# A change to a kernel

A Trainium2 kernel in raw Bass. Each change is traced through the code before it is run; then its result is given, and at the end why.

## The inputs

From the reference program:

~~~python
D_MODEL = 1024
BATCH = 1
SEQ = 512
DEPTH = 1
CHUNK = 64
D_MIX = D_MODEL
HEAD_DIM = 64
D_RWKV = D_MIX // 2
D_SB = D_MIX - D_RWKV
H_RWKV = D_RWKV // HEAD_DIM
H_SB = D_SB // HEAD_DIM
DECAY_LORA = 64
ICLR_LORA = 64
GATE_LORA = 128
VRES_LORA = 32
C_RWKV = 3 * D_RWKV + DECAY_LORA + ICLR_LORA + GATE_LORA
C_IN = C_RWKV + 3 * D_SB
SB_BLOCK = 128
N_EXPERTS = 32
TOP_K = 4
D_FF_EXPERT = D_MODEL
SWIGLU_ALPHA = 1.702
SWIGLU_LIMIT = 7.0
MOE_BLOCK = 128
NORM_EPS = 1e-6
GN_EPS = 1e-5 * HEAD_DIM
L2_EPS = 1e-12
CONV_WIDTH_A = D_MODEL // 2
CONV_K = 3
N_HEADS = 8
N_KV_GROUPS = 2
HEADS_PER_GROUP = N_HEADS // N_KV_GROUPS
ATTN_WIDTH = N_HEADS * HEAD_DIM
KV_WIDTH = N_KV_GROUPS * HEAD_DIM
CMP_BLOCK = 32
CMP_STRIDE = 16
SEL_BLOCK = 64
N_SEL = 16
WINDOW = 512
Q_BLOCK = 128
N_NSA_BRANCH = 3
ROPE_THETA = 10000.0
D_FF = 2816
N_MERGE = 2
EPS = 1e-6
NEG = -1e30
FORCE = 1e9
IN_COLS = sum(SPLIT_SIZES)
_drawn_inputs = setup_inputs
def setup_inputs(seed=0):
    out = dict(first_inputs(seed))
    for name, value in second_inputs(seed + 1).items():
        if name != "x":
            out[name + "_2"] = value
    return out
def setup_inputs(seed=0):
    import zlib
    import numpy as np
    out = dict(_drawn_inputs(seed))
    spreads = {}
    factors = {'norm1_g': 4.444,
     'decay_up': 2.854,
     'iclr_a0': 3.349,
     'k_k': 15.176,
     'lnx_w': 29.619,
     'lnx_b': 28.436,
     'q_norm_g': 6.024,
     'k_norm_g': 8.0,
     'sb_out_g': 18.217,
     'router_b': 15.018,
     'exp_b1': 8.0,
     'exp_b2': 25.41,
     'norm1_g_2': 3.165,
     'q_norm_g_2': 34.812,
     'k_norm_g_2': 34.208,
     'cmp_k_pe_2': 23.743,
     'cmp_v_pe_2': 33.072,
     'norm2_g_2': 15.36,
     'ffn_conv_b_2': 22.551,
     'norm2_g': 4.672}
    for name, (base, spread) in spreads.items():
        noise = np.random.default_rng([zlib.crc32(name.encode()), seed]).standard_normal(out[name].shape)
        drawn = base * np.exp(spread * noise) if base else spread * noise
        out[name] = jnp.asarray(drawn.astype(out[name].dtype))
    for name, factor in factors.items():
        out[name] = (out[name] * factor).astype(out[name].dtype)
    return out
~~~

## The kernel

This version passes the check below. Parts that the changes do not touch are left out, as marked.

~~~python
from contextlib import ExitStack
import numpy as np
import concourse.bass as bass
from concourse import mybir
ALU = mybir.AluOpType
ACT = mybir.ActivationFunctionType
AX = mybir.AxisListType
F32 = mybir.dt.float32
I32 = mybir.dt.int32
U32 = mybir.dt.uint32
BF16 = mybir.dt.bfloat16
P = 128
T = 512
D = 1024
KD = D // P
NT = T // P
HD = 64
NH = 8
EXPERTS = 32
TOP_K = 4
# ... lines 21 to 27 left out
TURN = float(2 * np.pi)
TURN_PARTS = (6.28125, float(np.float32(0.0019350051879882812)), float(np.float32(2 * np.pi - 6.28125 - 0.0019350051879882812)))
ROUNDER = 1.5 * 2.0 ** 23
PI_LOW = 3.1415925
DECAY_K = float(np.exp(-0.5))
# ... lines 33 to 36 left out
MAX_CHUNK = 4096
SLOTS = 6
QT4 = 4
SG = 32
GROUPS = 3
CAP = GROUPS * SG
MAX_PASS = -(-T // CAP)
# ... lines 44 to 59 left out
def constants():
# ... lines 61 to 64 left out
    row, col = i[:, None], i[None, :]
    put("ident", row == col)
    put("head_ones", row // HD == col // HD)
    put("ones", 1.0)
    put("neg_tri", -1.0 * (row >= col))
    put("neg_ones", -1.0)
    put("strict", row < col)
    put("incl", row <= col)
    put("incl_too", row <= col)
    put("sb_mask", np.where(row < col, 0.0, NEG))
    r64, c64 = row % HD, i[None, :HD]
# ... lines 76 to 80 left out
    put("hsel", np.concatenate([2 * n + row // HD == i[None, :16] for n in range(HEAD_TILES)], 1))
    put("iota", col)
    put("causal", np.where(col <= row, 0.0, NEG))
    end = np.arange(32) * CMP_STRIDE + CMP_BLOCK - 1
    ok = np.stack([end[None, :] <= (row + P * q) for q in range(4)], 1)
# ... lines 86 to 89 left out
    put("token", QT4 * np.concatenate([np.concatenate([i[:, None], np.full((P, 1), t * P)], 1) for t in range(NT)], 1))
    put("quarter", row // SG)
# ... lines 92 to 99 left out
class Plan:
    def __init__(self, keys, fixed):
        self.at = {k: i for i, k in enumerate(keys)}
# ... lines 103 to 149 left out
    before = [[("gu", KF - 5, 3)] * 2, [("gu", KF - 3, 3)] * 2, [("fd", 0, 7), ("fd", 0, 3)], [("fd", 1, 7), ("fd", 1, 3)]]
# ... lines 151 to 156 left out
def loop_fills():
    ends, total = [], 0
    for key in LOOP_FILLS:
        total += 4 if key[0] == "mg" else KD
        ends.append(total)
    out, done = [], 0
    for p in range(PAIRS):
        done += loop_steps(p)
        out.append([k for k, e in zip(LOOP_FILLS, ends) if done - loop_steps(p) < e <= done])
    assert done == total
    return out
def program(nc, a, out):
    loads = chunk_plan()
    slot_of = {c: s for c, s, _ in loads}
    load_of = {c: 1 + sum(slot_of[d] == slot_of[c] for d, _, _ in loads[:n]) for n, (c, _, _) in enumerate(loads)}
# ... lines 172 to 181 left out
    for t, key in enumerate([("ac", 2), ("ac", 3), ("ax", 0), ("ax", 1)]):
# ... lines 183 to 187 left out
    fixed = {key: 6 + i % 2 for i, key in enumerate([("ac", 2), ("ac", 3), ("ax", 0), ("ax", 1), ("ax", 2)] + LOOP_FILLS)}
# ... lines 189 to 205 left out
    with ExitStack() as ctx:
        def sb(name, shape, dt=F32):
            return ctx.enter_context(nc.sbuf_tensor(name, shape, dt))
        def sem(name):
            return ctx.enter_context(nc.semaphore(name))
        ring = sb("ring", [P, SLOTS * MAX_CHUNK])
# ... lines 212 to 215 left out
        arena = sb("arena", [P, 32 * T])
# ... lines 217 to 220 left out
        small = sb("small", [P, 132])
# ... lines 222 to 228 left out
        def A(i, n=1):
            return arena[:, i * T:(i + n) * T]
        def R(i, n=1):
# ... lines 232 to 236 left out
        tables_in, x_in, up_in = (sem(n) for n in ("tables_in", "x_in", "up_in"))
        slot_in = [sem(f"slot_in{s}") for s in range(SLOTS)]
        wo_in, moe_in = sem("wo_in"), sem("moe_in")
        ada_used = sem("ada_used")
        evac = [sem(f"evac{i}") for i in range(8)]
        filled = sem("filled")
        sq_ready, ss_done, rs_ready, h_ready = (sem(n) for n in ("sq_ready", "ss_done", "rs_ready", "h_ready"))
        tables_act, tables_dve, mod_mm, z_scaled = (sem(n) for n in ("tables_act", "tables_dve", "mod_mm", "z_scaled"))
        gates_lo, kk0_ready, kk2_ready, rk_ready, mid_ready, exp_ready = (sem(n) for n in (
            "gates_lo", "kk0_ready", "kk2_ready", "rk_ready", "mid_ready", "exp_ready"))
        prep_done = sem("prep_done")
        t1_mm, t1_sb, xn_mm, x_sb, xt_mm, xt_sb = (sem(n) for n in ("t1_mm", "t1_sb", "xn_mm", "x_sb", "xt_mm", "xt_sb"))
        inv_mm, inv_sb, am_mm, am_sb, y_sb, inverse_ready = (sem(n) for n in (
            "inv_mm", "inv_sb", "am_mm", "am_sb", "y_sb", "inverse_ready"))
        w_mm, w_sb, u_mm, u_sb, y_mm, s_mm, s_sb = (sem(n) for n in (
            "w_mm", "w_sb", "u_mm", "u_sb", "y_mm", "s_mm", "s_sb"))
        var_ready, std_ready, yn_ready = sem("var_ready"), sem("std_ready"), sem("yn_ready")
        mix_ready = sem("mix_ready")
        qk2_ready, qkn_ready = sem("qk2_ready"), sem("qkn_ready")
        l_mm, ln_ready, sp_ready, r_mm, r_masked, wt_ready, o_mm, o_sb = (sem(n) for n in (
            "l_mm", "ln_ready", "sp_ready", "r_mm", "r_masked", "wt_ready", "o_mm", "o_sb"))
        on_ready = sem("on_ready")
        dve_chain, act_chain = sem("dve_chain"), sem("act_chain")
        top_ready, eg_ready, route_ready, npass_ready = (sem(n) for n in (
            "top_ready", "eg_ready", "route_ready", "npass_ready"))
        w1_in = [sem(f"w1_in{k}") for k in range(KD)]
        w2_in = [sem(f"w2_in{q}") for q in range(QT4)]
        h2_out, rows_in, y_out, idx_used, y_free = (sem(n) for n in ("h2_out", "rows_in", "y_out", "idx_used", "y_free"))
        b1_in, w1_free, w2_free = (sem(n) for n in ("b1_in", "w1_free", "w2_free"))
        oh_ready, idx_mm, idx_f, idx_sb, gx_sb, glu_ready, lin_ready, sig_ready, act_ready = (sem(n) for n in (
            "oh_ready", "idx_mm", "idx_f", "idx_sb", "gx_sb", "glu_ready", "lin_ready", "sig_ready", "act_ready"))
# ... lines 268 to 275 stand in the diff
        cw_in = sem("cw_in")
        x2_ready, sums_ready = sem("x2_ready"), sem("sums_ready")
        scaled_ready = sem("scaled_ready")
        x2_tile, sq2_ready = sem("x2_tile"), sem("sq2_ready")
        qn_sq, qn_rt, q_ready, k_ready, kc_sq, kc_rt, kc_ready = (sem(n) for n in (
            "qn_sq", "qn_rt", "q_ready", "k_ready", "kc_sq", "kc_rt", "kc_ready"))
        cs_ready, cp_exp, cp_ready, co_mm, co_sb = (sem(n) for n in ("cs_ready", "cp_exp", "cp_ready", "co_mm", "co_sb"))
        s2_mm, mx_ready, p_ready, pt_mm, pt_sb, o2_mm, yb_ready = (sem(n) for n in (
            "s2_mm", "mx_ready", "p_ready", "pt_mm", "pt_sb", "o2_mm", "yb_ready"))
        hid_mm, hid_sb, kvc_mm = (sem(n) for n in ("hid_mm", "hid_sb", "kvc_mm"))
        mg_ready, conv_ready, silu_ready, out_sent = (sem(n) for n in ("mg_ready", "conv_ready", "silu_ready", "out_sent"))
# ... lines 287 to 304 left out
        hflat = hT[:, :, :].rearrange("p k t -> p (k t)")
# ... lines 306 to 312 left out
        LOW = [packed(hflat[:, g * T:(g + 1) * T]) for g in range(NT)]
        L21 = [packed(hflat[:, (4 + g) * T:(5 + g) * T]) for g in range(NT)]
# ... lines 315 to 318 left out
        am_first = hflat[:, 0:6 * T].rearrange("p (h n) -> p h n", h=NH)
        am_second = [x.rearrange("p (h n) -> p h n", h=4) for x in (A(28, 3), A(0, 3))]
        AM = lambda k, h: am_first[:, h, :] if k % 2 == 0 else am_second[h // 4][:, h % 4, :]
        W_sb = hflat[:, 6 * T:7 * T]
        U_sb = hflat[:, 7 * T:8 * T]
# ... lines 324 to 329 left out
        mids = small[:, 0:16].rearrange("p (c k) -> p c k", c=4)
        nmids = small[:, 16:32].rearrange("p (c k) -> p c k", c=4)
        emid = small[:, 32:48].rearrange("p (c k) -> p c k", c=4)
        dec = small[:, 48:64].rearrange("p (c k) -> p c k", c=4)
        omka = small[:, 64:68]
        omu = small[:, 68:68 + NZ]
        cond = small[:, 84:92]
        sigc = small[:, 92:100]
        hsum = small[:, 100:108]
        h2_tok = A(0, 8).rearrange("p (t n) -> p t n", t=NT)
        h2_d = nc.dram_tensor("h2_rows", (T, D), F32).ap()
        y_d = nc.dram_tensor("expert_rows", (EXPERTS * CAP, D), F32).ap()
        XR = A(0, 2)[:, 0:GROUPS * 256].rearrange("p (g n) -> p g n", g=GROUPS)
        h2_quarters = h2_d.rearrange("t (q n) -> (t q) n", q=QT4)
        h2_split = h2_tok.rearrange("p t (q k r) -> p t k q r", q=QT4, k=KD)
        XG = A(2, 2)[:, 0:KD * CAP].rearrange("p (k s) -> p k s", k=KD)
        wide = lambda i: A(i, 2)[:, 0:GROUPS * 256].rearrange("p (s n) -> p s n", s=GROUPS)
        G = wide(4)
        SGM = wide(6)
        LIN = wide(8)
        aT2 = A(10, 2)[:, 0:GROUPS * 256]
        aT2k = aT2.rearrange("p (s t c i) -> p s t c i", s=GROUPS, t=QT4, c=2)
        GT = G.rearrange("p s (t r c) -> p (s t) c r", t=QT4, c=2)
        Y = wide(12)
        OH = A(22)[:, 0:256].bitcast(BF16)[:, 0:NT * P].rearrange("p (t s) -> p t s", t=NT)
        OH_ID = A(22)[:, 256:320].bitcast(BF16)[:, 0:NT * 2 * GROUPS].rearrange("p (t g i) -> p t g i", t=NT, g=GROUPS)
        SLOT_GROUP = A(23)[:, 0:136].rearrange("p (t e) -> p t e", t=NT)
        SLOT_IN = A(23)[:, 136:272].rearrange("p (t e) -> p t e", t=NT)
        hid_psum = psum[:, 0:GROUPS * T].rearrange("p (s i n) -> p s i n", s=GROUPS, i=2)
        token = small[:, 4:4 + NT].bitcast(BF16).rearrange("p (t i) -> p t i", t=NT)
        picks = A(27).rearrange("p (i e) -> p i e", e=EXPERTS)
        GATE_T = A(26)[0:EXPERTS, :]
        B1_ROWS = hflat[:, 0:T]
# ... lines 363 to 369 stand in the diff
        SEL = route[:, 128:256].rearrange("p (t e) -> p t e", t=NT)
        GATE = route[:, 256:384].rearrange("p (t e) -> p t e", t=NT)
        GTMP = route[:, 384:416]
        POS = route[:, 416:416 + 4 * 34].rearrange("p (t e) -> p t e", t=NT)
        TOPV = route[:, 552:584].rearrange("p (t e) -> p t e", t=NT)
        TOPF = route[:, 584:616].rearrange("p (t e) -> p t e", t=NT)
        TOPG = route[:, 616:632].rearrange("p (t e) -> p t e", t=NT)
# ... lines 377 to 383 stand in the diff
        slot_token = small[:, 8:8 + GROUPS].bitcast(U32)
        slot_f = small[:, 0:GROUPS]
        choice_at = small[:, 48:64]
# ... lines 387 to 392 stand in the diff
        q_tok = A(0, 4).rearrange("p (t n) -> p t n", t=NT)
        kv_tok = A(4, 4).rearrange("p (t n) -> p t n", t=NT)
        kv_pe = [[A(8), A(30)], [A(9), A(31)]]
        QT = A(10, 4).rearrange("p (c t) -> p c t", c=4)
        KselT, KwinT = A(14), A(15)
# ... lines 398 to 440 left out
        place2, total = {}, [16 * sum(v == s for v in slot_of.values()) for s in range(SLOTS)]
        last_in = {}
        before = {}
        for n, (name, reader) in enumerate(chunks2):
# ... lines 445 to 449 left out
            total[s] += 16 * (2 if name == "kc" or name[0] == "fi" else 1)
            place2[name] = (s, total[s])
        for name, reader in down_loads():
            s = (4, 1)[name[1] % 2] + name[2]
            before[name] = reader
            total[s] += 16
            place2[name] = (s, total[s])
# ... lines 457 to 459 left out
        room = [hflat.rearrange("p (k t) -> p k t", t=HALF), A(KF, 10).rearrange("p (k t) -> p k t", t=HALF)]
# ... lines 461 to 506 left out
        def pieces_of(h):
# ... lines 508 to 510 left out
            return [(x, steps[at + n] if at + n < len(steps) else None) for n, x in enumerate(pieces)]
# ... lines 512 to 521 left out
        def _(sp):
# ... lines 523 to 531 left out
            for (kind, i), s, after in loads:
                if after is not None and kind == "ada" and s == 2 or kind == "win" and type(after) is int:
                    sp.wait_ge(ada_used, after + 1)
                elif after is not None:
# ... lines 536 to 539 left out
                dst = ring[:, s * MAX_CHUNK:s * MAX_CHUNK + KD * width].rearrange("p (k n) -> p k n", k=KD)
                sp.dma_start(dst, src).then_inc(slot_in[s], 16)
# ... lines 542 to 559 left out
            sp.sem_inc(w1_free, QT4 * KD)
            sp.sem_inc(w2_free, QT4 * KD)
            def load_w1(it, e):
                for k in range(KD):
                    sp.wait_ge(w1_free, it * (QT4 * KD) + QT4 * (k + 1))
                    sp.dma_start(w1_slot(k), w1_d[bass.ds(e, 1), k].rearrange("o p n -> p (o n)")).then_inc(w1_in[k], 16)
            def load_w2(it, e):
                for q in range(QT4):
                    sp.wait_ge(w2_free, it * (QT4 * KD) + QT4 * (2 * q + 2))
                    sp.dma_start(w2_pair(q), w2_d[bass.ds(e, 1), q].rearrange("o p n -> p (o n)")).then_inc(w2_in[q], 16)
# ... lines 570 to 574 left out
            passes = sp.value_load(n_pass[0:1, 0:1], min_val=1, max_val=MAX_PASS)
            last = sp.value_load(n_pass[0:1, 1:2], min_val=EXPERTS - 1, max_val=MAX_PASS * EXPERTS - 1)
            load_w1(1, 1)
            with sp.Fori(0, last - 1) as i:
                load_w1(i + 2, (i + 2) % EXPERTS)
                load_w2(i + 1, (i + 1) % EXPERTS)
            load_w2(last, EXPERTS - 1)
            w_in2 = a["w_in_2"][0].rearrange("(k p) n -> p k n", p=P)
            w_fi = a["w_ffn_in_2"][0].rearrange("(k p) n -> p k n", p=P)
            w_fo = a["w_ffn_out_2"][0].rearrange("(k p) n -> p k n", p=P)
# ... lines 585 to 592 stand in the diff
                got = slot_in[place2[name][0]]
                if name == "q2":
                    sp.dma_start(slot2(name, KD, 512), w_in2[:, :, Q2:Q2 + 512]).then_inc(got, 16)
                elif name == "kv2":
                    sp.dma_start(slot2(name, KD, 512), w_in2[:, :, KV2:KV2 + 512]).then_inc(got, 16)
                elif name == "kc":
# ... lines 599 to 603 left out
                elif name in ("wa", "wb"):
                    sp.dma_start(slot2(name, 4, D), w_a if name == "wa" else w_b).then_inc(got, 16)
# ... lines 606 to 608 left out
                elif name[0] == "w_o":
                    sp.dma_start(slot2(name, 4, D), w_o[:, 4 * name[1]:4 * name[1] + 4, :]).then_inc(got, 16)
# ... lines 611 to 627 left out
                sp.dma_start(o[:, 2 * q, :], xT[:, 2 * q, :]).then_inc(out_sent, 16)
            sp.wait_ge(out_sent, 16 * KD)
        @block.gpsimd
        def _(pool):
            pool.sem_inc(idx_used, 1)
            pool.sem_inc(y_free, 1)
# ... lines 634 to 639 stand in the diff
                pool.sem_inc(pool_turn, 1)
                for g in range(GROUPS):
                    pool.indirect_dma_start(XR[:, g, :], None, h2_quarters, bass.IndirectOffsetOnAxis(ap=slot_token[:, g:g + 1], axis=0))\
                        .then_inc(rows_in, 16)
                pool.wait_ge(rows_in, (j * LOOKS + n) * (16 * GROUPS) + 16 * GROUPS)
                pool.sem_inc(idx_used, 1)
            def store(j, e):
                pool.wait_ge(ye_sb, j * EXPERTS + (e + 2))
                pool.sem_inc(pool_turn, 1)
                for q in range(QT4):
                    dst = y_rows[bass.ds(e, 1)][:, :, :, q * 256:(q + 1) * 256].rearrange("a s i n -> i (a s) n")
                    pool.dma_start(dst, Y[q * SG:(q + 1) * SG]).then_inc(y_out, 16)
                pool.wait_ge(y_out, j * (16 * QT4 * EXPERTS) + e * (16 * QT4) + 16 * QT4)
                pool.sem_inc(y_free, 1)
            y_rows = y_d.rearrange("(e s i) n -> e s i n", s=GROUPS, i=SG)
# ... lines 655 to 674 stand in the diff
                src = a[name][0].rearrange("(i d) n -> d i n", d=HD)
                for g in range(2):
                    pool.dma_start(cmp_w1[j][g * HD:(g + 1) * HD, :, :], src).then_inc(cw_in, 16)
            for j, name in enumerate(("cmp_k_w2_2", "cmp_v_w2_2")):
                pool.dma_start(cmp_w2[j * HD:(j + 1) * HD, :], a[name][0]).then_inc(cw_in, 16)
        @block.scalar
        def _(act):
# ... lines 682 to 692 left out
            def root(stage):
                if stage != 2:
                    act.wait_ge(ss_done, (1, 2, None, 3)[stage])
                act.activation(rstd, bank[SS_BANK[stage]][:, :], ACT.Sqrt, scale=1.0 / D, bias=eps(0)).then_inc(rs_ready, 1)
# ... lines 697 to 752 left out
            act.activation(small[:, 32:48], small[:, 0:16], ACT.Exp, scale=-1.0).then_inc(exp_ready, 1)
# ... lines 754 to 846 left out
            for t in range(NT):
                for i in range(2):
                    take(("ht", t, i), h2_split[:, t, 4 * i:4 * i + 4], ACT.Copy,
                         bank[plan.bank(("ht", t, i))][:, :].rearrange("p (k q r) -> p k q r", k=4, q=QT4))
# ... lines 851 to 860 left out
            passes = act.value_load(n_pass[0:1, 0:1], min_val=1, max_val=MAX_PASS)
            def load_b1(e):
                rows = a["exp_b1"][0][bass.ds(e, 1), :].rearrange("o (m q x) -> o q m x", q=QT4, x=64)
                for q in range(QT4):
                    act.dma_start(B1_ROWS[q * SG:q * SG + 1].rearrange("p (m x) -> p m x", x=64), rows[:, q]).then_inc(b1_in, 16)
# ... lines 866 to 869 left out
            with act.Fori(0, passes) as j:
                load_b1(0)
                with act.Fori(0, EXPERTS - 1) as e:
# ... lines 873 to 879 left out
                act.wait_ge(mix_mm, j * (NT + KD) + (NT + KD))
# ... lines 881 to 1009 left out
        def _(dve):
# ... lines 1011 to 1023 left out
            def row(name):
# ... lines 1025 to 1040 left out
            def add_product(m, n, dst, kept):
# ... lines 1042 to 1045 left out
                dve.tensor_tensor(dst, kept[0], bank[b][:, 0:HALF], ALU.add).then_inc(evac[b], 1)
# ... lines 1047 to 1221 left out
            dve.sem_inc(qkn_ready, HEAD_TILES)
# ... lines 1223 to 1284 left out
            def take_step(step):
                if step is None:
# ... lines 1287 to 1383 left out
            for t in range(NT):
                b = plan.bank(("lg", t))
                dve.wait_ge(filled, plan.at["lg", t] + 1)
                link_evac(dve.tensor_tensor(LG[:, t, :], bank[b][:, 0:EXPERTS], row("router_b"), ALU.add), ("lg", t))
# ... lines 1388 to 1390 left out
            dve.tensor_tensor(TOPG, TOPV[:, :, 0:TOP_K], TOPV[:, :, 0:1].to_broadcast([P, NT, TOP_K]), ALU.subtract).then_inc(top_ready, 1)
# ... lines 1392 to 1394 left out
            link(dve.tensor_copy(TOPF, top_idx[:, :, :]))
            every = const("expert")[:, None, :].to_broadcast([P, NT, EXPERTS])
            for r in range(TOP_K):
                ins = dve.tensor_tensor(PICK[r], every, TOPF[:, :, r:r + 1].to_broadcast([P, NT, EXPERTS]), ALU.is_equal)
            link(ins)
            dve.tensor_tensor(SEL, PICK[0], PICK[1], ALU.add)
            link(dve.tensor_tensor(GATE, PICK[2], PICK[3], ALU.add))
            link(dve.tensor_tensor(SEL, SEL, GATE, ALU.add))
# ... lines 1403 to 1406 left out
            link(dve.tensor_tensor(TOPG, TOPG, GSUM[:, :, None].to_broadcast([P, NT, TOP_K]), ALU.mult))
            for r in range(TOP_K):
                ins = dve.tensor_tensor(PICK[r], PICK[r], TOPG[:, :, r:r + 1].to_broadcast([P, NT, EXPERTS]), ALU.mult)
            link(ins)
            dve.tensor_tensor(GATE, PICK[0], PICK[1], ALU.add)
            link(dve.tensor_tensor(PICK[2], PICK[2], PICK[3], ALU.add))
            link_to(dve.tensor_tensor(GATE, GATE, PICK[2], ALU.add), route_ready)
            for t in range(NT):
                b = plan.bank(("pos", t))
                dve.wait_ge(filled, plan.at["pos", t] + 1)
                link_evac(dve.scalar_tensor_tensor(out=POS[:, t, 0:EXPERTS], in0=bank[b][:, 0:EXPERTS], scalar=1.0, in1=SEL[:, t, :],
                                                   op0=ALU.add, op1=ALU.mult), ("pos", t))
            link(dve.tensor_scalar(POS[:, :, 0:EXPERTS], POS[:, :, 0:EXPERTS], -1.0, None, ALU.add))
            link(dve.memset(POS[:, :, EXPERTS:EXPERTS + 2], -1.0))
# ... lines 1421 to 1423 left out
            link(dve.tensor_scalar(NPF[:, 1:2], NPF[:, 0:1], CAP + 0.5, 1.0, ALU.is_gt, ALU.add))
            for n in range(2, MAX_PASS):
                link(dve.scalar_tensor_tensor(out=NPF[:, 1:2], in0=NPF[:, 0:1], scalar=n * CAP + 0.5, in1=NPF[:, 1:2],
                                              op0=ALU.is_gt, op1=ALU.add))
            link(dve.tensor_scalar(NPF[:, 2:3], NPF[:, 1:2], float(EXPERTS), -1.0, ALU.mult, ALU.add))
            dve.tensor_copy(n_pass[:, :], NPF[:, 1:3]).then_inc(npass_ready, 1)
            dve.sem_inc(lin_ready, 1)
            dve.sem_inc(ye_sb, 1)
            dve.sem_inc(aT_sb, 1)
            dve.sem_inc(gx_sb, 1)
# ... lines 1434 to 1440 stand in the diff
                dve.stream_shuffle(B1_ALL, B1_ROWS, [0] * SG).then_inc(moe_chain, 1)
            def mark_slots(j, n):
                dve.wait_ge(idx_mm, j * LOOKS + n + 1)
                for t in range(NT):
                    dve.tensor_scalar(OH[:, t, :].rearrange("p (q s) -> p q s", q=QT4), const("iota", SG)[:, None, :].to_broadcast([P, QT4, SG]), SLOT_IN[:, t, bass.ds(n, 1)], None, ALU.is_equal)
                    ins = dve.scalar_tensor_tensor(out=OH_ID[:, t, :, :], in0=const("iota", GROUPS)[:, :, None].to_broadcast([P, GROUPS, 2]),
                                                   scalar=SLOT_GROUP[:, t, bass.ds(n, 1)], op0=ALU.is_equal, op1=ALU.mult,
                                                   in1=token[:, t, None, :].to_broadcast([P, GROUPS, 2]))
                ins.then_inc(oh_ready, 1)
            def split_slots(j):
                dve.tensor_scalar(SLOT_GROUP, POS, float(SG), None, ALU.is_ge).then_inc(choice_chain, 1)
                dve.wait_ge(choice_chain, j * CHOICE_LINKS + 1)
                dve.scalar_tensor_tensor(out=SLOT_GROUP, in0=POS, scalar=2.0 * SG, in1=SLOT_GROUP, op0=ALU.is_ge, op1=ALU.add).then_inc(choice_chain, 1)
                dve.wait_ge(choice_chain, j * CHOICE_LINKS + 2)
                dve.scalar_tensor_tensor(out=SLOT_IN, in0=SLOT_GROUP, scalar=-float(SG), in1=POS, op0=ALU.mult, op1=ALU.add).then_inc(choice_chain, 1)
                dve.wait_ge(choice_chain, j * CHOICE_LINKS + 3)
            def turn_rows(j, n):
                dve.wait_ge(rows_in, (j * LOOKS + n) * (16 * GROUPS) + 16 * GROUPS)
                dve.wait_ge(w1_free, (j * EXPERTS + n) * (QT4 * KD) + QT4 * KD)
                dve.transpose(XG.rearrange("p k (g s) -> p g k s", g=GROUPS), XR.rearrange("p g (k r) -> p g k r", k=KD)).then_inc(gx_sb, 1)
            def look_up(j, n):
                i = j * LOOKS + n
                dve.wait_ge(idx_mm, i + 2)
                dve.tensor_reduce(slot_f, bank[7][:, 0:2 * GROUPS].rearrange("p (g i) -> p g i", g=GROUPS), AX.X, ALU.add).then_inc(idx_f, 1)
# ... lines 1465 to 1467 left out
            def activations(j, e):
                it = j * EXPERTS + e
                dve.wait_ge(moe_chain, it * LINKS + 1)
                dve.wait_ge(aT_sb, it + 1)
                dve.wait_ge(w1_free, it * (QT4 * KD) + 2 * QT4 * KD)
                half = lambda i: (hid_psum[:, :, i, :], B1[:, None, i, :].to_broadcast([P, GROUPS, 256]))
                dve.tensor_tensor(G, *half(0), ALU.add).then_inc(moe_chain, 1)
                dve.wait_ge(moe_chain, it * LINKS + 2)
                dve.tensor_scalar(G, G, 7.0, None, ALU.min).then_inc(glu_ready, 1)
                dve.tensor_tensor(LIN, *half(1), ALU.add).then_inc(lin_ready, 1)
                dve.wait_ge(lin_ready, it + 2)
                dve.tensor_scalar(LIN, LIN, 7.0, -7.0, ALU.min, ALU.max).then_inc(moe_chain, 1)
                dve.wait_ge(moe_chain, it * LINKS + 3)
                dve.scalar_tensor_tensor(out=LIN, in0=LIN, scalar=1.0, in1=G, op0=ALU.add, op1=ALU.mult).then_inc(moe_chain, 1)
                dve.wait_ge(moe_chain, it * LINKS + 4)
                dve.wait_ge(sig_ready, it + 1)
                dve.tensor_tensor(G, LIN, SGM, ALU.mult).then_inc(act_ready, 1)
            def turn_activations(j, e):
                it = j * EXPERTS + e
                dve.wait_ge(act_ready, it + 1)
                dve.wait_ge(w2_free, it * (QT4 * KD) + QT4 * KD)
                dve.transpose(aT2.rearrange("p (m c i) -> p m c i", c=2, i=SG), GT).then_inc(aT_sb, 1)
            def take_rows(j, e):
                it = j * EXPERTS + e
                dve.wait_ge(w2_free, it * (QT4 * KD) + 2 * QT4 * KD)
                dve.wait_ge(y_free, it + 1)
                dve.tensor_copy(Y, psum[:, 3 * T:3 * T + GROUPS * 256].rearrange("p (s n) -> p s n", s=GROUPS)).then_inc(ye_sb, 1)
            by_tile = lambda x: x.rearrange("p (t r) -> p t r", t=NT)
            with dve.Fori(0, passes) as j:
# ... lines 1497 to 1500 left out
                turn_rows(j, 0)
                bias_arrived(j, 0)
                mark_slots(j, 2)
                spread_bias()
                turn_rows(j, 1)
                activations(j, 0)
                turn_activations(j, 0)
                look_up(j, 2)
                for t in range(NT):
                    for r in range(TOP_K):
                        ins = dve.scalar_tensor_tensor(out=picks[:, t * TOP_K + r, :], in0=const("expert"), scalar=TOPF[:, t, r:r + 1],
                                                       in1=POS[:, t, 0:EXPERTS], op0=ALU.is_equal, op1=ALU.mult)
                ins.then_inc(choice_chain, 1)
# ... lines 1514 to 1530 stand in the diff
                    turn_rows(j, e + 2)
                    activations(j, e + 1)
# ... lines 1533 to 1554 stand in the diff
                                             op0=ALU.mult, op1=ALU.add).then_inc(x2_tile, 1)
                dve.memset(GATE_T, 0.0)
                dve.tensor_scalar(POS, POS, -float(CAP), None, ALU.add).then_inc(passed, 1)
                dve.wait_ge(passed, j + 1)
            dve.sem_inc(x2_ready, 1)
            norm_plain(2, "norm1_g_2")
# ... lines 1561 to 1600 left out
            for t in range(NT):
# ... lines 1602 to 1606 left out
                link(dve.tensor_tensor(q, q, row("q_norm_g_2")[:, None, :].to_broadcast([P, 8, HD]), ALU.mult))
                src = q_tok[:, t, :].rearrange("p (j c d) -> p j c d", j=2, c=4)
                dst = q_tok[:, t, :].rearrange("p (c j d) -> p j c d", j=2, c=4)
                link_to(rotate(8, src[:, :, :, 0:32], src[:, :, :, 32:64], dst[:, :, :, 0:32], dst[:, :, :, 32:64], t), q_ready)
                k = kk_tok(t)
                link(dve.tensor_tensor(k, k, stats[:, t, 8:12].rearrange("p (b g) -> p b g", b=2)[:, :, :, None].to_broadcast([P, 2, 2, HD]), ALU.mult))
                g = row("k_norm_g_2")[:, HD:3 * HD].rearrange("p (b d) -> p b d", b=2)[:, :, None, :].to_broadcast([P, 2, 2, HD])
# ... lines 1614 to 1624 left out
            dve.tensor_tensor(halves(kcn), halves(kcn), row("k_norm_g_2")[0:N_CMP, None, 0:HD].to_broadcast([N_CMP, 2, HD]), ALU.mult)\
# ... lines 1626 to 1745 left out
            def sum_act(i):
# ... lines 1747 to 1756 left out
                for dst, x, y in ops:
                    dve.tensor_tensor(dst, x, y, ALU.subtract).then_inc(h_ready, 1)
# ... lines 1759 to 1810 left out
        def _(pe):
            mm = pe.matmul
            def turn(key, parts, rows=P):
                b = plan.bank(key)
                pe.wait_ge(evac[b], plan.turn(key))
                for c, x in enumerate(parts):
                    ins = pe.transpose(bank[b][0:rows, c * P:(c + 1) * P], x, ident)
                ins.then_inc(filled, 1)
            def fill(key, parts, cols=T, tiles_from=None):
# ... lines 1820 to 1822 left out
                dst = bank[b][:, 0:cols]
                for i, (l, r) in enumerate(parts):
                    if tiles_from is not None:
                        pe.wait_ge(h_ready, tiles_from + i + 1)
                    ins = mm(dst, l, r, start=(i == 0), stop=(i == len(parts) - 1))
# ... lines 1828 to 1962 left out
            def small_products(dst, left, right, signal):
                for h in range(NH):
                    for half in range(2):
                        ps = slice(HD * half, HD * half + HD)
                        ins = mm(dst[ps, h * HD:(h + 1) * HD], left[ps, h, :], right[ps, h, :], start=True, stop=True)
# ... lines 1968 to 2049 left out
            def do_step(step):
                if step is None:
# ... lines 2052 to 2079 left out
            def sums(h, kts):
                pe.wait_ge(sp_ready, h * NT + NT)
                for kt in kts:
                    dst = sb_sums(kt)
                    ins = mm(dst, const("neg_tri"), sb_e(h, kt), start=False, stop=True, skip_group_check=True)
                    for k2 in range(kt + 1, NT):
                        ins = mm(dst[:, (k2 - kt) * P:], const("neg_ones"), sb_e(h, k2), start=False, stop=True, skip_group_check=True)
# ... lines 2087 to 2173 left out
            for t in range(NT):
                ins = pe.transpose(bank[b][0:EXPERTS, t * P:(t + 1) * P], GATE[:, t, :], ident)
# ... lines 2176 to 2180 left out
            pe.sem_inc(idx_mm, 1)
            pe.wait_ge(npass_ready, 1)
            passes = pe.value_load(n_pass[0:1, 0:1], min_val=1, max_val=MAX_PASS)
            def number_slots(j, n):
                pe.wait_ge(oh_ready, j * LOOKS + (n + 1))
                for t in range(NT):
                    ins = mm(bank[7][:, 0:2 * GROUPS], OH[:, t, :], OH_ID[:, t, :, :],
                             start=(t == 0), stop=(t == NT - 1))
                ins.then_inc(idx_mm, 1)
            def hidden(j, e):
                it = j * EXPERTS + e
                pe.wait_ge(gx_sb, j * TURNS + (e + 2))
                pe.wait_ge(lin_ready, it + 1)
                for k in range(KD):
                    pe.wait_ge(w1_in[k], it * 16 + 16)
                    w = w1_slot(k).rearrange("p (m q x) -> p q m x", q=QT4, x=64)
                    for s in range(GROUPS):
                        for q in range(QT4):
                            ins = mm(bank[s][q * SG:(q + 1) * SG, :], XG[:, k, s * SG:(s + 1) * SG], w[:, q],
                                     start=(k == 0), stop=(k == KD - 1))
                            if s == GROUPS - 1:
                                ins.then_inc(w1_free, 1)
            def rows(j, e):
                it = j * EXPERTS + e
                pe.wait_ge(aT_sb, it + 2)
                pe.wait_ge(ye_sb, it + 1)
                for k in range(KD):
                    if k % 2 == 0:
                        pe.wait_ge(w2_in[k // 2], it * 16 + 16)
                    for s in range(GROUPS):
                        for q in range(QT4):
                            ins = mm(bank[3 + s // 2][q * SG:(q + 1) * SG, (s % 2) * 256:(s % 2 + 1) * 256], aT2k[:, s, k // 2, k % 2, :],
                                     w2_slot(k)[:, q * 256:(q + 1) * 256], start=(k == 0 and s != 1), stop=(k == KD - 1),
                                     skip_group_check=True)
                            if s == GROUPS - 1:
                                ins.then_inc(w2_free, 1)
            with pe.Fori(0, passes) as j:
                number_slots(j, 0)
                number_slots(j, 1)
# ... lines 2220 to 2230 stand in the diff
                for m in range(KD):
# ... lines 2232 to 2238 stand in the diff
                        if m == KD - 1 or t == NT - 1:
                            ins.then_inc(mix_mm, 1)
                for k in range(KD):
                    pe.wait_ge(sq2_ready, j * KD + (k + 1))
                    ins = mm(bank[SS_BANK[2]][:, :], ones, square2[:, k, :], start=(k == 0), stop=(k == KD - 1))
                ins.then_inc(mix_mm, 1)
# ... lines 2245 to 2325 left out
            def turn_compressed(t):
                pe.wait_ge(cp_ready, t + 1)
                for i in range(2):
                    turn(("cT", t, i), [crow[t % 2][:, (4 * i + c) * N_CMP:(4 * i + c + 1) * N_CMP] for c in range(4)], rows=N_CMP)
# ... lines 2330 to 2367 left out
            def loop_products():
                for key in LOOP_FILLS:
                    b = plan.bank(key)
                    if key[0] == "mg":
# ... lines 2372 to 2375 left out
                        w = slot2("wa", 4, D)
# ... lines 2377 to 2384 left out
                    for i, (l, r) in enumerate(parts):
# ... lines 2386 to 2432 left out
            wb = slot2("wb", 4, D)
# ... lines 2434 to 2440 left out
            for m in range(KD):
                fill(("w_o", m), [(slot2(("w_o", k // 4), 4, D)[:, k % 4, m * P:(m + 1) * P], mix2(k)) for k in range(KD)])
# ... lines 2443 to 2496 left out
def kernel(**inputs):
# ... lines 2498 to 2523 left out
    a = {n: nc.dram_tensor(f"in_{n}", x.shape, mybir.dt.from_np(x.dtype), kind="ExternalInput").ap() for n, x in arrays.items()}
# ... lines 2525 to 2528 left out
~~~

## The check

Each version is built for the chip and then run in the instruction-level simulator with its race detector on. The run must end, and the outputs must be finite and agree with the reference within bounds. A version can fail by a data race, a semaphore race, a deadlock, NaN or inf, wrong values, a read of memory that it has not written, or a refusal by the build. The simulator fills memory that was never written with NaN and refuses most reads of bytes that still belong to an earlier tile. The race detector takes semaphore waits and drains, with what follows from them, as order. Queue order serves between TensorE's matmuls and transposes, except in the row-tile case below; on another engine it does not order a compute instruction's write after an earlier compute instruction's read, whatever the distance. It also counts as data races, when nothing orders them, two engines on one PSUM bank and 32-partition quadrant, reads included; two matmuls from different row tiles of one tiling mode into one bank and quadrant; and two Pool instructions in which different Q7 cores both read or both write the same 16 partitions, the cores being counted from each operand's start partition. A wait on an engine's compute instruction covers its earlier compute instructions. Most reads of SBUF or PSUM bytes last written under another tensor's name are refused, padding included.

## Change 1, to the kernel above

~~~diff
--- before.py
+++ after.py
@@ -268,8 +268,9 @@
         aT_sb, ye_sb = (sem(n) for n in ("aT_sb", "ye_sb"))
         rows_ready, mix_mm, sum_ready, choice_chain, passed = (sem(n) for n in (
             "rows_ready", "mix_mm", "sum_ready", "choice_chain", "passed"))
-        yr_in = [sem(f"yr_in{t}") for t in range(NT - 1)]
-        yr_last = [sem(f"yr_last{r}") for r in range(TOP_K)]
+        yr_in = [sem(f"yr_in{t}") for t in range(NT)]
+        late_in = sem("late_in")
+        yr_last = [sem(f"yr_last{t}") for t in range(NT)]
         square2 = A(0, KD).rearrange("p (k t) -> p k t", k=KD)
         SS_BANK = (4, 0, 0, 4)
         moe_chain, pool_turn = sem("moe_chain"), sem("pool_turn")
@@ -363,7 +364,11 @@
         B1_ALL = hflat[:, T:2 * T]
         B1 = B1_ALL.rearrange("p (i n) -> p i n", i=2)
         B2 = hflat[0:EXPERTS, 4 * T:6 * T]
-        YR = [A(i, 2) for i in (14, 16, 18, 20, 0, 2, 4, 6, 8, 10, 12, 22, 24, 30, 14, 16)]
+        yr_room = [A(14, 2), A(16, 2), A(18, 2), A(20, 2), A(24, 2), A(30, 2), hflat[:, 2 * T:4 * T], hflat[:, 6 * T:8 * T]]
+        YR = yr_room + [yr_room[i] for i in (1, 2, 3, 5)] + [yr_room[6], yr_room[7], A(0, 2), A(2, 2)]
+        TOTAL = YR[::TOP_K]
+        YR_LATE = [[A(4, 2), A(6, 2), A(8, 2), yr_room[2]], [yr_room[3], yr_room[5], yr_room[7], A(0, 2)]]
+        LATE = (EXPERTS - 2, EXPERTS - 1)
         router_w = A(31)[:, 0:KD * EXPERTS].rearrange("p (k n) -> p k n", k=KD)
         route = A(28, 2)
         LG = route[:, 0:128].rearrange("p (t e) -> p t e", t=NT)
@@ -377,7 +382,7 @@
         GSUM = route[:, 632:636]
         PICK = [route[:, 640 + 128 * r:768 + 128 * r].rearrange("p (t e) -> p t e", t=NT) for r in range(3)] + [LG]
         NPF = route[:, 636:640]
-        LOOKS = EXPERTS + 2
+        LOOKS = EXPERTS + 1
         TURNS = EXPERTS + 1
         top_idx = sb("top_idx", [P, NT, 8], U32)
         n_pass = sb("n_pass", [P, 2], I32)
@@ -387,6 +392,9 @@
         choice_in = small[:, 64:80]
         choice_gate = small[:, 80:96]
         choice_row = small[:, 16:32].bitcast(U32)
+        late_at = small[:, 96:104].rearrange("p (t i) -> p t i", t=NT)
+        late_gate = small[:, 104:112].rearrange("p (t i) -> p t i", t=NT)
+        late_row = small[:, 112:120].bitcast(U32).rearrange("p (t i) -> p t i", t=NT)
         w1_slot = lambda k: ring[:, k * 2 * FF:(k + 1) * 2 * FF]
         w2_pair = lambda q: ring[:, KD * 2 * FF + q * 2 * D:KD * 2 * FF + (q + 1) * 2 * D]
         w2_slot = lambda k: w2_pair(k // 2)[:, (k % 2) * D:(k % 2 + 1) * D]
@@ -585,8 +593,8 @@
             w_a = a["w_a_out_2"][0].rearrange("(k p) n -> p k n", p=P)
             w_b = a["w_b_out_2"][0].rearrange("(k p) n -> p k n", p=P)
             w_o = a["w_o_2"][0].rearrange("(k p) n -> p k n", p=P)
-            for r in range(TOP_K):
-                sp.wait_ge(yr_last[r], passes * 16)
+            for t in range(NT):
+                sp.wait_ge(yr_last[t], passes * 16)
             for name, _ in chunks2:
                 if before[name]:
                     sp.wait_ge(filled, plan.at[before[name]] + 1)
@@ -634,6 +642,8 @@
             pool.wait_ge(h2_out, 16)
             pool.wait_ge(npass_ready, 1)
             passes = pool.value_load(n_pass[0:1, 0:1], min_val=1, max_val=MAX_PASS)
+            CHOICE_STEPS = 11
+            CHOICE_LINKS = CHOICE_STEPS + NT * (TOP_K + 1)
             def gather(j, n):
                 pool.wait_ge(idx_sb, j * LOOKS + (n + 1))
                 pool.wait_ge(gx_sb, j * TURNS + (n + 1))
@@ -655,20 +665,35 @@
             with pool.Fori(0, passes) as j:
                 for n in range(3):
                     gather(j, n)
-                with pool.Fori(0, EXPERTS - 1) as e:
+                with pool.Fori(0, EXPERTS - 2) as e:
                     gather(j, e + 3)
                     store(j, e)
-                store(j, EXPERTS - 1)
                 pool.wait_ge(rows_ready, j + 1)
                 pool.sem_inc(pool_turn, 1)
-                for i in range(NT * TOP_K):
-                    if i == 14:
-                        pool.wait_ge(sum_ready, j * NT + 1)
-                        pool.wait_ge(mix_mm, j * (NT + KD) + 1)
+                for t in range(NT):
+                    if t >= 2:
+                        pool.wait_ge(choice_chain, j * CHOICE_LINKS + CHOICE_STEPS + TOP_K * (t - 1))
+                        if t == 3:
+                            pool.wait_ge(gx_sb, j * TURNS + (EXPERTS + 2))
+                            pool.wait_ge(w1_free, (j * EXPERTS + EXPERTS) * (QT4 * KD) + QT4 * KD)
                         pool.sem_inc(pool_turn, 1)
-                    landed = yr_last[i % TOP_K] if i // TOP_K == NT - 1 else yr_in[i // TOP_K]
-                    pool.indirect_dma_start(YR[i], None, y_d, bass.IndirectOffsetOnAxis(ap=choice_row[:, i:i + 1], axis=0))\
-                        .then_inc(landed, 16)
+                    for r in range(TOP_K):
+                        i = t * TOP_K + r
+                        pool.indirect_dma_start(YR[i], None, y_d, bass.IndirectOffsetOnAxis(ap=choice_row[:, i:i + 1], axis=0))\
+                            .then_inc(yr_in[t], 16)
+                store(j, LATE[0])
+                pool.wait_ge(aT_sb, j * EXPERTS + (EXPERTS + 1))
+                pool.wait_ge(choice_chain, j * CHOICE_LINKS + CHOICE_STEPS + TOP_K * 3)
+                pool.sem_inc(pool_turn, 1)
+                for t in range(NT):
+                    pool.indirect_dma_start(YR_LATE[0][t], None, y_d, bass.IndirectOffsetOnAxis(ap=late_row[:, t, 0:1], axis=0))\
+                        .then_inc(late_in, 16)
+                store(j, LATE[1])
+                pool.wait_ge(choice_chain, j * CHOICE_LINKS + CHOICE_STEPS + TOP_K * NT)
+                pool.sem_inc(pool_turn, 1)
+                for t in range(NT):
+                    pool.indirect_dma_start(YR_LATE[1][t], None, y_d, bass.IndirectOffsetOnAxis(ap=late_row[:, t, 1:2], axis=0))\
+                        .then_inc(yr_last[t], 16)
                 pool.wait_ge(passed, j + 1)
             pool.wait_ge(x2_ready, 1)
             for j, name in enumerate(("cmp_k_w1_2", "cmp_v_w1_2")):
@@ -1434,7 +1459,8 @@
             dve.wait_ge(npass_ready, 1)
             passes = dve.value_load(n_pass[0:1, 0:1], min_val=1, max_val=MAX_PASS)
             LINKS = 4
-            CHOICE_LINKS = 8 + NT * (TOP_K - 1)
+            CHOICE_STEPS = 11
+            CHOICE_LINKS = CHOICE_STEPS + NT * (TOP_K + 1)
             def bias_arrived(j, e):
                 dve.wait_ge(b1_in, (j * EXPERTS + e) * (16 * QT4) + 16 * QT4)
             def spread_bias():
@@ -1514,17 +1540,27 @@
                 dve.wait_ge(choice_chain, j * CHOICE_LINKS + 4)
                 dve.tensor_reduce(choice_at, picks, AX.X, ALU.add).then_inc(choice_chain, 1)
                 dve.wait_ge(choice_chain, j * CHOICE_LINKS + 5)
-                dve.tensor_scalar(choice_in, choice_at, 0.0, float(CAP - 1), ALU.max, ALU.min).then_inc(choice_chain, 1)
+                dve.tensor_scalar(choice_in, choice_at, 0.0, float(CAP - 1), ALU.max, ALU.min)
+                dve.tensor_scalar(late_at, POS[:, :, LATE[0]:LATE[1] + 1], 0.0, float(CAP - 1), ALU.max, ALU.min).then_inc(choice_chain, 1)
                 dve.wait_ge(choice_chain, j * CHOICE_LINKS + 6)
                 dve.scalar_tensor_tensor(out=by_tile(GTMP[:, 0:NT * TOP_K]), in0=TOPF[:, :, 0:TOP_K], scalar=float(CAP),
                                          in1=by_tile(choice_in), op0=ALU.mult, op1=ALU.add)
+                for i, e in enumerate(LATE):
+                    dve.tensor_scalar(late_row[:, :, i], late_at[:, :, i], float(e * CAP), None, ALU.add)
+                dve.tensor_tensor(late_gate, late_at, POS[:, :, LATE[0]:LATE[1] + 1], ALU.is_equal)
                 dve.tensor_tensor(choice_gate, choice_in, choice_at, ALU.is_equal).then_inc(choice_chain, 1)
                 dve.wait_ge(choice_chain, j * CHOICE_LINKS + 7)
-                dve.tensor_copy(choice_row, GTMP[:, 0:NT * TOP_K])
+                dve.tensor_scalar(choice_row, GTMP[:, 0:NT * TOP_K], float(LATE[0] * CAP - 1), None, ALU.min)
+                dve.tensor_tensor(late_gate, late_gate, GATE[:, :, LATE[0]:LATE[1] + 1], ALU.mult)
                 dve.tensor_tensor(by_tile(choice_gate), by_tile(choice_gate), TOPG, ALU.mult).then_inc(choice_chain, 1)
                 dve.wait_ge(choice_chain, j * CHOICE_LINKS + 8)
+                dve.tensor_scalar(by_tile(choice_in), TOPF[:, :, 0:TOP_K], LATE[0] - 0.5, None, ALU.is_lt).then_inc(choice_chain, 1)
+                dve.wait_ge(choice_chain, j * CHOICE_LINKS + 9)
+                dve.tensor_tensor(choice_gate, choice_gate, choice_in, ALU.mult).then_inc(choice_chain, 1)
+                dve.wait_ge(choice_chain, j * CHOICE_LINKS + 10)
                 dve.sem_inc(rows_ready, 1)
-                with dve.Fori(0, EXPERTS - 1) as e:
+                dve.sem_inc(choice_chain, 1)
+                with dve.Fori(0, EXPERTS - 2) as e:
                     bias_arrived(j, e + 1)
                     mark_slots(j, e + 3)
                     spread_bias()
@@ -1533,22 +1569,37 @@
                     take_rows(j, e)
                     turn_activations(j, e + 1)
                     look_up(j, e + 3)
-                take_rows(j, EXPERTS - 1)
+                def add_row(t, n, row, gate, done):
+                    if n == 0:
+                        ins = dve.tensor_scalar(TOTAL[t], row, gate, None, ALU.mult)
+                    else:
+                        ins = dve.scalar_tensor_tensor(out=TOTAL[t], in0=row, scalar=gate, in1=TOTAL[t], op0=ALU.mult, op1=ALU.add)
+                    ins.then_inc(done, 1)
+                def sum_rows(t):
+                    dve.wait_ge(yr_in[t], j * (16 * TOP_K) + 16 * TOP_K)
+                    for r in range(TOP_K):
+                        if r:
+                            dve.wait_ge(choice_chain, j * CHOICE_LINKS + CHOICE_STEPS + t * TOP_K + r)
+                        add_row(t, r, YR[t * TOP_K + r], choice_gate[:, t * TOP_K + r:t * TOP_K + r + 1], choice_chain)
+                bias_arrived(j, LATE[1])
+                spread_bias()
+                sum_rows(0)
+                sum_rows(1)
+                turn_rows(j, EXPERTS)
+                activations(j, LATE[1])
+                take_rows(j, LATE[0])
+                turn_activations(j, LATE[1])
+                sum_rows(2)
+                sum_rows(3)
+                take_rows(j, LATE[1])
+                dve.wait_ge(late_in, j * (16 * NT) + 16 * NT)
+                dve.wait_ge(choice_chain, j * CHOICE_LINKS + CHOICE_STEPS + NT * TOP_K)
                 for t in range(NT):
-                    if t < NT - 1:
-                        dve.wait_ge(yr_in[t], j * (16 * TOP_K) + 16 * TOP_K)
-                    total = YR[t * TOP_K]
-                    for r in range(TOP_K):
-                        if t == NT - 1:
-                            dve.wait_ge(yr_last[r], j * 16 + 16)
-                        gate = choice_gate[:, t * TOP_K + r:t * TOP_K + r + 1]
-                        if r == 0:
-                            ins = dve.tensor_scalar(total, total, gate, None, ALU.mult)
-                        else:
-                            dve.wait_ge(choice_chain, j * CHOICE_LINKS + (8 + t * (TOP_K - 1) + r))
-                            ins = dve.scalar_tensor_tensor(out=total, in0=YR[t * TOP_K + r], scalar=gate, in1=total,
-                                                           op0=ALU.mult, op1=ALU.add)
-                        ins.then_inc(choice_chain if r < TOP_K - 1 else sum_ready, 1)
+                    add_row(t, TOP_K, YR_LATE[0][t], late_gate[:, t, 0:1], choice_chain)
+                for t in range(NT):
+                    dve.wait_ge(yr_last[t], j * 16 + 16)
+                    dve.wait_ge(choice_chain, j * CHOICE_LINKS + CHOICE_STEPS + NT * TOP_K + t + 1)
+                    add_row(t, TOP_K + 1, YR_LATE[1][t], late_gate[:, t, 1:2], sum_ready)
                 for m in range(KD):
                     dve.wait_ge(mix_mm, j * (NT + KD) + (NT + m))
                     dve.scalar_tensor_tensor(out=xT[:, m, :], in0=bank[m][:, :], scalar=mod[:, 40 + m:41 + m], in1=xT[:, m, :],
@@ -2220,11 +2271,13 @@
                 pe.wait_ge(idx_sb, j * LOOKS + 2)
                 hidden(j, 0)
                 number_slots(j, 2)
-                with pe.Fori(0, EXPERTS - 1) as e:
+                with pe.Fori(0, EXPERTS - 2) as e:
                     hidden(j, e + 1)
                     rows(j, e)
                     pe.wait_ge(idx_sb, j * LOOKS + e + 3)
                     number_slots(j, e + 3)
+                hidden(j, EXPERTS - 1)
+                rows(j, EXPERTS - 2)
                 rows(j, EXPERTS - 1)
                 pe.wait_ge(moe_in, 32)
                 pe.wait_ge(ye_sb, j * EXPERTS + (EXPERTS + 1))
@@ -2232,7 +2285,7 @@
                     mm(bank[m][:, :], B2[:, m * P:(m + 1) * P], GATE_T, start=True, stop=True)
                 for t in range(NT):
                     pe.wait_ge(sum_ready, j * NT + (t + 1))
-                    total = YR[t * TOP_K]
+                    total = TOTAL[t]
                     for m in range(KD):
                         ins = mm(bank[m][:, t * P:(t + 1) * P], total[:, m * P:(m + 1) * P], ident, start=False, stop=True,
                                  skip_group_check=True)
~~~

### Trace

1. Hunks in order.
- Semaphores: `yr_in` becomes 4, `late_in` is new, `yr_last` is per tile.
- Rooms: `yr_room` holds 8 two-column areas. `YR`, `TOTAL`, `YR_LATE` and `LATE` = (30, 31) are built over it.
- `LOOKS` goes from 34 to 33.
- `late_at`, `late_gate` and `late_row` take `small` columns 96 to 120.
- SP: the final waits on `yr_last` run per tile.
- Pool: `CHOICE_LINKS`, 30 loop trips, 16 early row gathers, then `store(30)`, 4 late gathers, `store(31)`, 4 more.
- DVE: new choice steps, a loop of 30 trips, `sum_rows` spread through the tail, late sums.
- PE: a loop of 30 trips, then `hidden(31)`, `rows(30)`, `rows(31)`; `TOTAL[t]` feeds the mix.

2. Counts of `choice_chain` in pass 0. `split_slots` gives 1 to 3, picks 4, the reduce 5, `choice_in` with `late_at` 6, the row and gate group 7, the next group 8, the `is_lt` mask 9, the masked gate 10, and `dve.sem_inc(choice_chain, 1)` 11. `sum_rows` adds 4 per tile: 15, 19, 23, 27. The first late loop adds 4: 31. `CHOICE_LINKS` = 11 + 4*5 = 31, so pass 1 starts on the right base. The second late loop increments `sum_ready` 4 times, matching `j * NT + (t + 1)`.

3. Is the reuse of `choice_in` ordered? Its readers are the GTMP op and the `is_equal` into `choice_gate`. The latter increments to 7, and a wait on it covers the GTMP op before it. The rewrite comes after the wait for 8. `choice_gate` is then multiplied after the wait for 9. Those accesses are ordered.

4. New operands. `late_row` is a U32 view written by `tensor_scalar` with an add of 2880 or 2976; values stay below 3072 and exact in fp32. `choice_row` is capped at 30*96-1 = 2879, so early gathers touch only experts 0 to 29. The loop stores exactly those experts and waits for `y_out`, so no DRAM row is read before it is written. Who else uses `small` columns 96 to 120 at this time is partly in left-out lines; `sigc` and `hsum` are the names printed there.

5. Look counts. Marks run n = 0 to 32 (two before the loop by the PE's count, then 2, then e+3 up to 32), which is 33 per pass, equal to `LOOKS`. Pool gathers 0, 1, 2 and 3 to 32: 33. `turn_rows` runs 0, 1, 2 to 31 in the loop, then `EXPERTS` = 32: 33 = `TURNS`. With the initial increment, `gx_sb` ends at 34, which is what the t == 3 wait `EXPERTS + 2` asks.

6. Does the tail deadlock? DVE `sum_rows(0)` and `sum_rows(1)` need `yr_in[0]` and `yr_in[1]` at 64; Pool issues those 8 gathers with no wait between. `turn_rows(32)` needs `w1_free` 32*32+32 from `hidden(31)`, which needs `gx_sb` 33 and `lin_ready` 32, both given in the loop. `take_rows(30)` needs `rows(30)`, which asks `aT_sb` 32 (1 + 31) and `ye_sb` 31 (1 + 30), and `y_free` 31 (1 + 30). `turn_activations(31)` needs `w2_free` of `rows(30)`. Pool t = 3 waits for `gx_sb` 34, after `sum_rows(1)` on DVE, and `sum_rows(1)` needs nothing from t = 3. No cycle appears.

7. Which room does each gather land in? `YR[0..7]` are rooms 0 to 7, so t = 0 has rooms 0, 1, 2, 3 and t = 1 has rooms 4, 5, 6, 7. `YR[8..11]` come from `(1, 2, 3, 5)`, so t = 2 has rooms 1, 2, 3 and 5. `YR[12..15]` are rooms 6, 7, `A(0, 2)`, `A(2, 2)`. Totals are rooms 0, 4, 1, 6.

8. What guards the reuse at t = 2? The line is `pool.wait_ge(choice_chain, ... CHOICE_STEPS + TOP_K * (t - 1))`. At t = 2 it asks for 11 + 4 = 15, the value after `sum_rows(0)`. That frees rooms 1, 2 and 3. Room 5, `A(30, 2)`, is `YR[5]`, row r = 1 of t = 1. Its reader is `add_row(1, 1, YR[5], ...)`, which waits for 11 + 4 + 1 = 16 and raises the count to 17.

9. Could another line order the gather into `YR[11]` after that read? Between the wait for 15 and the issue stand only `pool.sem_inc(pool_turn, 1)` and the gathers of `YR[8..10]`, with no wait. Pool never waits on `yr_in[1]`, so even the earlier DMA write of `YR[5]` is not known to have landed. The Trainium skill's DMA page states that two DMAs are not ordered by engine or queue and that only the completion semaphore gives order. So two writes to `A(30, 2)` are unordered, and the write of `YR[11]` is unordered with the DVE read of `YR[5]`. The missing edge exists in pass 0 on every schedule.

10. Does the same fault appear at t = 3? Its wait is 19, after `sum_rows(1)`, and rooms 6 and 7 were `YR[6]` and `YR[7]`. `A(0, 2)` is `XR`, last read by `turn_rows(32)`, covered by `gx_sb` 34. `A(2, 2)` is `XG`, last read by `hidden(31)`, covered by `w1_free`. Ordered.

11. Late rooms. `YR_LATE[0]` uses G, SGM, LIN and room 2. `aT_sb` 33 comes after `turn_activations(31)`, so G, SGM and LIN are done; 23 covers `YR[9]`. `YR_LATE[1]` uses rooms 3, 5, 7 and `A(0, 2)`, the last read at counts up to 27, which is awaited. Ordered.

12. Late sums: the first loop waits for `late_in` 64 and count 27; the second waits 27 + t + 1 before touching `TOTAL[t]`. PE reads `TOTAL[t]` only after `sum_ready`. Ordered.

13. Weighing. Counts, look numbers and late rooms agree. The fault is room 5 reused by tile 2's last gather behind a wait that covers tile 0 only. The race detector should report it in the first pass, ahead of any comparison of values, which might even come out right by timing. Forecast: a data race on `A(30, 2)`.

Verdict before the run: it fails with a data race (chance of passing: 4 in 100).

### Result

The version failed with a data race.

~~~text
RaceCondition: Single-core race (core 0)
WRITE(arena) without proper synchronization with prior op WRITE(arena) that updates yr_in1 to 32, but this WRITE only waited on yr_in1 >= 0. Both are SDMA packets (numbered per (queue, engine) ring, over the whole run, in the order their producers registered them): prior is packets on SWDGE queue 0 (qPoolDynamic) engines 0,1,2,3,4,5,6,7,8,9,10,11,12,13,14,15 (#224 on engine 0); current is packets on SWDGE queue 0 (qPoolDynamic) engines 0,1,2,3,4,5,6,7,8,9,10,11,12,13,14,15 (#230 on engine 0): same ring (engine 0), but no packet from #224 up to (not including) #230 carries DMB or WB, and a bit  [cut]
Prior Instruction I-580 :  PL DMACopy out=[dt.float32@arena_set+15360:[[16384, 128], [1, 1024]]] in=[dt.float32@expert_rows_set:[[1024, 3072], [1, 1024]], dt.uint32@small_set+21:[[132, 128], [1, 1]], R[Pool_last_index_578]] queue=qPoolDynamic mode=Copy oob_is_err=True cce_op=AluOpType.bypass single_packet=False ant_dge_precooked=False  update:S[yr_in1]+=16
Current Instruction I-604 :  PL DMACopy out=[dt.float32@arena_set+15360:[[16384, 128], [1, 1024]]] in=[dt.float32@expert_rows_set:[[1024, 3072], [1, 1024]], dt.uint32@small_set+27:[[132, 128], [1, 1]], R[Pool_last_index_602]] queue=qPoolDynamic mode=Copy oob_is_err=True cce_op=AluOpType.bypass single_packet=False ant_dge_precooked=False  update:S[yr_in2]+=16
~~~

## Trying a fix

Steps 8 and 9 found it: I-580 is `YR[5]` (index column 16 + 5, `yr_in1` to 32), I-604 is `YR[11]` (16 + 11), both at 15360 = 30 * 512. The last gather needs count 17, room 5's read; waiting there leaves `YR[8]` to `YR[10]` early.

~~~diff
--- before.py
+++ after.py
@@ -680,4 +680,7 @@
                     for r in range(TOP_K):
                         i = t * TOP_K + r
+                        if i == 2 * TOP_K + 3:
+                            pool.wait_ge(choice_chain, j * CHOICE_LINKS + CHOICE_STEPS + TOP_K + 2)
+                            pool.sem_inc(pool_turn, 1)
                         pool.indirect_dma_start(YR[i], None, y_d, bass.IndirectOffsetOnAxis(ap=choice_row[:, i:i + 1], axis=0))\
                             .then_inc(yr_in[t], 16)
~~~

Count 17 follows the read of `YR[5]`, which itself waited for `yr_in[1]` at 64, so both the old write and its read precede `YR[11]`. `sum_rows(1)` needs only gathers already issued, so no cycle arises, and `choice_chain` keeps its total of 31. The remaining risks are a fault hidden so far: `store(30)` beside early gathers of `y_d`, should the table count as read whole, or `small` columns 96 to 120. Chance of passing: 82 in 100.

The patched version passed the check.

The pass confirms that the wait for 17 cures the reported race; neither risk named in the forecast showed. The patched version was not run on a chip. Of the early gathers it holds back only the one into `YR[11]`, which now starts after tile 1's four rows have landed and after the first two operations of `sum_rows(1)`, a multiply and a multiply-add; `YR[8]` to `YR[10]` still wait for 15, and tile 3 already waited for 19. The extra `pool_turn` increment was not tested alone.

## Why change 1 failed

The deciding rule comes from the message and from the Trainium skill's DMA page: a shared ring or queue does not order two DMA writes, and the completion semaphore does. Before the change the first 14 row gathers had rooms of their own, and the last two reused tile 0's rooms only after `sum_ready` showed tile 0 summed.

A chip is exposed too: a late `YR[5]` write could spoil tile 2's row, or an early `YR[11]` could replace tile 1's row before it is added (not run).

The trace in hindsight. The forecast was right, by the real cause. Steps 8 and 9 decided it and hold. The message names the write against write pair of step 9; the DVE read hazard beside it is not in the message.

Step 4 left the other users of `small` columns 96 to 120 open because lines are left out. The failing run stopped at the first race, so it did not settle the orders claimed in steps 10 to 12; the patched version ran through those lines, and the check found no fault there.

To carry over. When gather buffers are reassigned to later tiles, list for each reused room the last write into it and the last read of it, and check that what the new DMA has waited for follows both; the whole tile need not be done. One room taken from a later tile is not covered by a wait sized for the others.
